# A change to a kernel

A Trainium2 kernel in Tile. Each change is traced through the code before it is run; then its result is given, and at the end why.

## The inputs

From the reference program:

~~~python
D_MODEL = 1024
BATCH = 1
SEQ = 1024
DEPTH = 2
DEC_BATCH = 1
DEC_SEQ = 32
PAST_LEN = 256
CHUNK = 64
N_A = DEPTH // 2
N_B = DEPTH - N_A
POOL_WINDOWS = (2, 4, 8, 16)
POOL_GROUP = D_MODEL // 8
POOL_WIDTH = 4 * POOL_GROUP
POOL_HIST = max(POOL_WINDOWS) - 1
N_DIFF_HEADS = 4
DIFF_HEAD_DIM = D_MODEL // 16
DIFF_V_DIM = 2 * DIFF_HEAD_DIM
DIFF_Q_WIDTH = N_DIFF_HEADS * 2 * DIFF_HEAD_DIM
DIFF_OUT_WIDTH = N_DIFF_HEADS * DIFF_V_DIM
N_MEM = 256
N_MEM_HEADS = 4
MEM_HEAD_DIM = D_MODEL // 8
MEM_WIDTH = N_MEM_HEADS * MEM_HEAD_DIM
MIX_IN = POOL_WIDTH + MEM_WIDTH
MIX_OUT = POOL_WIDTH + MEM_WIDTH
D_FF = 4 * D_MODEL
Q_BLOCK = 128
EPS = 1e-6
kernel_name = "yoco_pool_diffattn_streaming_step"
_drawn_inputs = setup_inputs
def setup_inputs(seed: int = 0) -> dict:
    key = jax.random.key(seed)
    ks = iter(jax.random.split(key, 32))
    f32 = jnp.float32
    nrm = lambda shape, s=1.0: jax.random.normal(next(ks), shape, f32) * s
    gain = lambda shape: 1.0 + 0.05 * jax.random.normal(next(ks), shape, f32)
    return {
        "x_prompt": nrm((BATCH, SEQ, D_MODEL)),
        "x_sample": nrm((DEC_BATCH, DEC_SEQ, D_MODEL)),
        "mem_prompt": nrm((BATCH, N_MEM, D_MODEL)),
        "cache_k": nrm((DEC_BATCH, PAST_LEN, N_DIFF_HEADS, DIFF_V_DIM)),
        "cache_v": nrm((DEC_BATCH, PAST_LEN, N_DIFF_HEADS, DIFF_V_DIM)),
        "cache_mem_k": nrm((DEPTH, DEC_BATCH, N_MEM, N_MEM_HEADS, MEM_HEAD_DIM)),
        "cache_mem_v": nrm((DEPTH, DEC_BATCH, N_MEM, N_MEM_HEADS, MEM_HEAD_DIM)),
        "state_pool": nrm((N_A, DEC_BATCH, POOL_HIST, POOL_WIDTH)),
        "g_attn": gain((DEPTH, D_MODEL)),
        "w_in": nrm((DEPTH, D_MODEL, MIX_IN), D_MODEL ** -0.5),
        "w_out": nrm((DEPTH, MIX_OUT, D_MODEL), MIX_OUT ** -0.5),
        "g_mem": gain((DEPTH, D_MODEL)),
        "w_mem_kv": nrm((DEPTH, D_MODEL, 2 * MEM_WIDTH), D_MODEL ** -0.5),
        "g_ffn": gain((DEPTH, D_MODEL)),
        "w_ff1": nrm((DEPTH, D_MODEL, D_FF), D_MODEL ** -0.5),
        "w_ff2": nrm((DEPTH, D_FF, D_MODEL), D_FF ** -0.5),
        "w_pool": nrm((N_A, 4, POOL_GROUP, POOL_GROUP), POOL_GROUP ** -0.5),
        "pool_scale": gain((N_A, POOL_WIDTH)),
        "lambda_qk": nrm((N_B, 4, DIFF_HEAD_DIM), 0.1),
        "g_subln": gain((N_B, DIFF_V_DIM)),
        "g_kv": gain((D_MODEL,)),
        "w_kv": nrm((D_MODEL, 2 * N_DIFF_HEADS * DIFF_V_DIM), D_MODEL ** -0.5),
        "g_final": gain((D_MODEL,)),
    }
def setup_inputs(seed=0):
    import zlib
    import numpy as np
    out = dict(_drawn_inputs(seed))
    spreads = {}
    factors = {'g_subln': 4.257}
    for name, (base, spread) in spreads.items():
        noise = np.random.default_rng([zlib.crc32(name.encode()), seed]).standard_normal(out[name].shape)
        drawn = base * np.exp(spread * noise) if base else spread * noise
        out[name] = __import__('jax').numpy.asarray(drawn.astype(out[name].dtype))
    for name, factor in factors.items():
        out[name] = (out[name] * factor).astype(out[name].dtype)
    return out
~~~

## The kernel

This version passes the check below. Parts that the changes do not touch are left out, as marked.

~~~python
import math
from contextlib import ExitStack
import numpy as np
import concourse.bass as bass
import concourse.tile as tile
from concourse import mybir
F32 = mybir.dt.float32
F32R = mybir.dt.float32r
AF = mybir.ActivationFunctionType
ALU = mybir.AluOpType
AX = mybir.AxisListType
D = 1024
SEQ = 1024
NS = 32
NT = SEQ + NS
GW = 352
# ... lines 17 to 22 left out
SC_MEM = 128.0 ** -0.5
SC_DIFF = 64.0 ** -0.5
NB = 16
YOFF = 896
GA, GM, GF, GKV, GFIN, PSC, GSUB = 0, 16, 32, 48, 56, 64, 68
class Kern:
    def __init__(self, ctx, tc, t):
        self.ctx, self.tc, self.nc, self.t = ctx, tc, tc.nc, t
    def mm3(self, ps, ah, al, bh, bl, first, last):
        mm = self.nc.tensor.matmul
        mm(ps, lhsT=ah, rhs=bh, start=first, stop=False)
        mm(ps, lhsT=ah, rhs=bl, start=False, stop=False)
        mm(ps, lhsT=al, rhs=bh, start=False, stop=last)
# ... lines 36 to 57 stand in the diff
    def g_dense(self, ps, W, g):
        hi, lo = W
        for c in range(C):
            self.mm3(ps, hi[:, c, :], lo[:, c, :], self.xh[g][:, c, :], self.xl[g][:, c, :],
                     c == 0, c == C - 1)
            yield 0.45
    def stile(self):
        return self.sctile()[:, :512]
    def mmtile(self):
        return self.psum.tile([128, 512], F32, tag="mm", name="mm", bufs=2)
    def dntile(self):
        return self.psum.tile([128, 512], F32, tag="dn", name="dn", bufs=2)
    def sctile(self):
        return self.psum.tile([128, 1024], F32, tag="sc", name="sc", bufs=2)
    def alloc_x(self, g):
        h = self.xpool.tile([128, C, GW], F32R, tag=f"xh{g}", name=f"xh{g}")
        l = self.xpool.tile([128, C, GW], F32R, tag=f"xl{g}", name=f"xl{g}")
        self.xh[g], self.xl[g] = h, l
# ... lines 76 to 83 left out
    def rstd(self, acc, n, pool, r, tile=None, tags=(("rs_a", 1), ("rs_y", 1))):
        nc = self.nc
        N = r.shape[-1]
        ps = (tile or self.stile)()[:, :N]
        nc.tensor.matmul(ps, lhsT=self.ones, rhs=acc, start=True, stop=True)
        a, y = [pool.tile([128, N], F32, tag=tag, name=tag, bufs=bufs) for tag, bufs in tags]
        eps = self.epsc
        nc.scalar.activation(y, ps, AF.Ln, bias=eps, scale=1.0 / n)
        nc.scalar.activation(a, ps, AF.Identity, bias=eps, scale=1.0 / n)
        nc.scalar.activation(y, y, AF.Exp, scale=-0.5)
        nc.scalar.activation(r, y, AF.Square)
        nc.vector.scalar_tensor_tensor(r, a, -0.5, r, ALU.mult, ALU.mult)
        nc.vector.scalar_tensor_tensor(r, r, 1.5, y, ALU.add, ALU.mult)
# ... lines 97 to 107 stand in the diff
        nc.scalar.preload_act_table_set("natural_log_exp_and_others")
        self.wpool = ctx.enter_context(tc.tile_pool(name="wpool", bufs=1))
        self.xpool = ctx.enter_context(tc.tile_pool(name="xpool", bufs=1))
        self.xh, self.xl, self.rs = [None] * NG, [None] * NG, [None] * NG
        b = self.base
        self.gains = b.tile([128, 69], F32, name="gains")
        nc.sync.dma_start(self.gains, t["gains"])
        self.ones = b.tile([128, 128], F32, name="ones")
        nc.vector.memset(self.ones, 1.0)
        self.epsc = b.tile([128, 1], F32, name="epsc")
        nc.vector.memset(self.epsc, EPS)
        self.kscr = [[self.dram.tile([128, 256], F32, name=f"kscr{l}{h}") for h in range(4)] for l in range(2)]
        self.vscr = [[self.dram.tile([128, 2, 128], F32, name=f"vscr{l}{h}") for h in range(4)] for l in range(2)]
        self.oscr = [[self.dram.tile([128, NT], F32, name=f"oscr{l}{c}") for c in range(8)] for l in range(2)]
        self.xscr = [self.dram.tile([128, C, GW], F32, name=f"xscr{g}") for g in range(NG)]
    def setup_late(self):
# ... lines 124 to 128 left out
        for i in range(0, 1152, 1024):
            n = min(1024, 1152 - i)
            dt = self.wpool.tile([128, 1024], F32, tag="wraw", name="dt", bufs=2)
            nc.sync.dma_start(dt[:, :n], t["dtab"][:, i:i + n])
            nc.gpsimd.tensor_copy(self.dtab[:, i:i + n], dt[:, :n])
        for h in range(4):
            nc.gpsimd.tensor_scalar(self.slid[:, h, :], self.ident, 8.0 * SLOPES[h], 1.0, ALU.mult, ALU.mult)
        lq = self.wpool.tile([128, 512], F32, tag="wraw", name="lq", bufs=2)
# ... lines 137 to 139 left out
        nc.vector.tensor_tensor(pr, lv[:, :, 0, :], lv[:, :, 1, :], ALU.mult)
# ... lines 141 to 145 left out
        nc.vector.tensor_scalar(self.lam, ex[:, 0:1], ex[:, 1:2], LAM_INIT, ALU.subtract, ALU.add)
        self.gsub = b.tile([128, 1], F32, name="gsub")
        nc.vector.tensor_scalar(self.gsub, self.gains[:, GSUB:GSUB + 1], 1.0 - LAM_INIT, None, ALU.mult)
# ... lines 149 to 153 left out
        acc = p.tile([128, 256], F32, tag="mks", name="macc", bufs=2)
        for c in range(C):
            self.sumsq_add(acc, self.mx[:, c, :], c == 0, p, 256, "mvs")
        self.rstd(acc, D, p, self.mr, None, (("mvs", 2), ("mvs", 2)))
    def mem_gain(self, l, p):
        nc = self.nc
        self.mh = p.tile([128, C, 256], F32R, tag="mh", name="mh")
        self.ml = p.tile([128, C, 256], F32R, tag="ml", name="ml")
        for c in range(C):
            k = GM + 8 * l + c
            g = self.gains[:, k:k + 1]
            nc.scalar.mul(self.mh[:, c, :], self.mx[:, c, :], g)
            nc.vector.scalar_tensor_tensor(self.ml[:, c, :], self.mx[:, c, :], g, self.mh[:, c, :].bitcast(F32),
# ... lines 167 to 173 stand in the diff
            yield 0.33
        s = p.tile([128, 256], F32, tag="mks", name="mks", bufs=2)
        nc.vector.tensor_tensor(s, ps, self.mr, ALU.mult)
        if j < 4:
            nc.sync.dma_start(t["mem_k"][l, j], s)
            nc.sync.dma_start(self.kscr[l][j], s)
            return
        yield 0.0
        pt = self.dntile()[:, :256]
        for a in range(2):
            nc.tensor.transpose(pt[:, 128 * a:128 * a + 128], s[:, 128 * a:128 * a + 128], self.ident)
        s2 = p.tile([128, 2, 128], F32, tag="mvs", name="mvs", bufs=2)
        nc.scalar.copy(s2.rearrange("p a b -> p (a b)"), pt)
        nc.sync.dma_start(t["mem_v"][l, j - 4], s2)
# ... lines 188 to 194 stand in the diff
        for g in range(NG):
            ps = self.dntile()[:, :GW]
            yield from self.g_dense(ps, W, g)
            qf = p.tile([128, GW], F32, tag="qf", name="qf", bufs=2)
            nc.vector.tensor_tensor(qf, ps, self.rs[g], ALU.mult)
            for a, lo, hi in ((0, 0, 512), (1, 512, SEQ)):
                lo, hi = max(lo, g * GW), min(hi, (g + 1) * GW)
                if lo < hi:
                    s = slice(lo - 512 * a, hi - 512 * a)
                    self.split(q[a][:, 0, s], q[a][:, 1, s], qf[:, lo - g * GW:hi - g * GW], nc.gpsimd)
            if g == NG - 1:
                nc.gpsimd.tensor_copy(qs[:, h, :], qf[:, GW - NS:])
        out[h] = q
    def mem_load_kv(self, l, h, p):
# ... lines 209 to 213 left out
        self.split(k[:, 0], k[:, 1], kr)
        vr = p.tile([128, 2, 128], F32, tag="mkr", name="mvr", bufs=1)
        nc.sync.dma_start(vr, self.vscr[l][h])
        self.split(v[:, 0], v[:, 1], vr)
        return k, v
    def mem_scores(self, p, kv, q, key):
        nc = self.nc
        k = kv[0]
        sc = self.sctile()
# ... lines 223 to 228 left out
        for i in range(4):
            v4 = pr[:, 256 * i:256 * i + 256]
            nc.gpsimd.tensor_scalar(v4, v4, rs[:, i:i + 1], 1.0, ALU.mult, ALU.mult)
# ... lines 232 to 234 left out
    def mem_values(self, l, h, half, p, kv, pr):
# ... lines 236 to 238 left out
        for a in range(2):
# ... lines 240 to 245 left out
            self.split(ph, pl, pt)
            parts.append((ph, pl))
# ... lines 248 to 255 left out
    def mem_sample(self, l, p, qs):
        nc, t = self.nc, self.t
        if l:
            kv = p.tile([128, 2, 4, 256], F32, tag="v", name="kvm", bufs=1)
            kc, vc = kv[:, 0], kv[:, 1].rearrange("p h (a e) -> p h a e", a=2)
        else:
            kc = self.qp.tile([128, 4, 256], F32, tag="q", name="mkc", bufs=self.nq)
            vc = self.qp.tile([128, 4, 2, 128], F32, tag="q", name="mvc", bufs=self.nq)
        nc.scalar.dma_start(kc, t["cmk"][l])
        nc.scalar.dma_start(vc, t["cmv"][l])
        yield from self.wait(3)
        sc = self.stile()
        for h in range(4):
            nc.tensor.matmul(sc[NS * h:NS * h + NS, :256], lhsT=qs[:, h, :], rhs=kc[:, h, :], start=True, stop=True)
        pr, rs = self.softmax(p, sc, 128, 1, 256, SC_MEM)
        nc.gpsimd.tensor_scalar(pr, pr, rs[:, 0:1], 1.0, ALU.mult, ALU.mult)
        yield from self.wait(4)
        pt = self.mmtile()[:, :256]
        for a in range(2):
            nc.tensor.transpose(pt[:, 128 * a:128 * a + 128], pr[:, 128 * a:128 * a + 128], self.ident)
        aT = p.tile([128, 256], F32, tag="aTh", name="msT", bufs=2)
        nc.scalar.copy(aT, pt)
        yield from self.wait(2)
        po = self.mmtile()[:, :128]
        for h in range(4):
            for a in range(2):
                b = 128 * a + NS * h
                nc.tensor.matmul(po[:, NS * h:NS * h + NS], lhsT=vc[:, h, a, :], rhs=aT[:, b:b + NS],
                                 start=a == 0, stop=a == 1)
        o = p.tile([128, 4, NS], F32, tag="os", name="oss", bufs=2)
        nc.scalar.copy(o.rearrange("p a b -> p (a b)"), po)
        for h in range(4):
            nc.sync.dma_start(self.oscr[l][4 + h][:, SEQ:], o[:, h, :])
        yield 0.6
    def mem_unit(self, l, p, fill, qq, sample):
        for h in range(4):
            kv = self.mem_load_kv(l, h, p)
            self.need(fill, qq, h)
            if h == 3:
                self.side.append(sample)
            for half in range(2):
                yield from self.backlog(1)
                yield from self.mem_scores(p, kv, qq[h][half], ("m", l, h, half))
                self.later(2, self.mem_values(l, h, half, p, kv, self.mem_pr))
    def until(self, key):
        while key not in self.done:
            yield None
    def wait(self, w):
        while w > 0:
            yield 1.0
            w -= 1.0
    def drive(self, units, fill, ratio):
        self.queue, self.side, self.round = [], [], 0
        for unit in units:
            while self.step(unit, fill, ratio):
                pass
        idle = iter(())
        while self.queue or self.side:
            self.step(idle, fill, ratio)
    def step(self, unit, fill, ratio):
        w = next(unit, None)
        alive = w is not None
        owed = w or 0.0
        while self.queue and self.queue[0][0] <= self.round:
            t = next(self.queue[0][1], None)
            if t is None:
                self.queue.pop(0)
                continue
            owed += t
            break
        for x in list(self.side):
            t = next(x, None)
            if t is None:
# ... lines 329 to 333 left out
        while owed > 0:
            t = next(fill, -1.0)
            if t is None or t < 0:
                break
            owed -= t
        return alive
    def backlog(self, n):
        while len(self.queue) > n:
            yield 0.3
    def later(self, rounds, gen):
        self.queue.append((self.round + rounds, gen))
    def need(self, fill, where, k):
        while k not in where:
            t = next(fill, 0.0)
            assert t is not None or k in where
    def softmax(self, p, sc, P, n, W, scale, tag="pA3"):
        nc = self.nc
        st = p.tile([128, 16], F32, tag="st", name="st", bufs=4)
        pr = p.tile([128, n * W], F32, tag=tag, name="pr", bufs=2)
        nc.vector.tensor_reduce(st[:P, 0:n], sc[:P, :n * W].rearrange("p (a b) -> p a b", a=n), AX.X, ALU.max)
        nc.vector.tensor_scalar(st[:P, 4:4 + n], st[:P, 0:n], -scale, None, ALU.mult)
        for i in range(n):
            s = slice(W * i, W * i + W)
            nc.scalar.activation(pr[:P, s], sc[:P, s], AF.Exp, bias=st[:P, 4 + i:5 + i], scale=scale,
                                 accum_out=st[:P, 8 + i:9 + i])
        nc.vector.reciprocal(st[:P, 12:12 + n], st[:P, 8:8 + n])
        return pr, st[:, 12:16]
    def pool_tile(self, g):
        nc, t = self.nc, self.t
        U = self.qp.tile([128, 30 + SEQ + NS], F32, tag="q", name="U", bufs=self.nq)
        nc.gpsimd.memset(U[:, 0:15], 0.0)
        nc.sync.dma_start(U[:, 15 + SEQ:30 + SEQ], t["hist"][g])
        return U
    def pool_dense(self, W, U, gg, tile=None):
        nc = self.nc
        ps = (tile or self.dntile)()[:, :GW]
        yield from self.g_dense(ps, W, gg)
        n = min(GW, SEQ - gg * GW)
# ... lines 372 to 383 stand in the diff
        E = 30 + SEQ + NS
        nc.sync.dma_start(t["pool_p"][g], U[:, SEQ:SEQ + 15])
        nc.sync.dma_start(t["pool_s"][g], U[:, SEQ + 15 + NS:])
        src = U
        for k in range(g + 1):
            lo, sh = (2 << k) - 1, 1 << k
            dst = self.qp.tile([128, E], F32, tag="q", name="S", bufs=self.nq)
            (nc.gpsimd if g else nc.vector).tensor_tensor(dst[:, lo:], src[:, lo:], src[:, lo - sh:E - sh], ALU.add)
            src = dst
        df = src
        e = p.tile([128, 16], F32, tag="edge", name="edge", bufs=1)
        nc.vector.tensor_tensor(e[:, :w], src[:, 15:15 + w], self.icnt[:, :w], ALU.mult)
        nc.vector.scalar_tensor_tensor(df[:, 15:15 + SEQ], src[:, 15:15 + SEQ], 1.0 / w, U[:, 15:15 + SEQ],
                                       ALU.mult, ALU.subtract)
        nc.vector.scalar_tensor_tensor(df[:, 30 + SEQ:], src[:, 30 + SEQ:], 1.0 / w, U[:, 30 + SEQ:],
                                       ALU.mult, ALU.subtract)
        nc.vector.tensor_tensor(df[:, 15:14 + w], e[:, :w - 1], U[:, 15:14 + w], ALU.subtract)
        dh = self.qp.tile([128, NT], F32R, tag="q", name="dh", bufs=self.nq)
        dl = self.qp.tile([128, NT], F32R, tag="q", name="dl", bufs=self.nq)
        self.split(dh[:, :SEQ], dl[:, :SEQ], df[:, 15:15 + SEQ])
        self.split(dh[:, SEQ:], dl[:, SEQ:], df[:, 30 + SEQ:])
        out[g] = (dh, dl)
    def pool_out(self, g, p, d):
        dh, dl = d
        nc = self.nc
        sc = self.gains[:, PSC + g:PSC + g + 1]
        for gg in range(NG):
            s = slice(gg * GW, (gg + 1) * GW)
            ps = self.mmtile()[:, :GW]
            self.mm3(ps, self.wph[:, g, :], self.wpl[:, g, :], dh[:, s], dl[:, s], True, True)
            o = p.tile([128, GW], F32, tag="os", name="po", bufs=2)
# ... lines 415 to 421 stand in the diff
            self.claim(p, (("qf", GW, 2), ("st", 16, 4), ("pA3", 1024, 2), ("aTh", 512, 2), ("aTl", 512, 2),
# ... lines 423 to 428 stand in the diff
                        pass
            wr = p.tile([128, 4, 128], F32, tag="pA3", name="wpr", bufs=2)
            self.wph = p.tile([128, 4, 128], F32R, name="wph")
            self.wpl = p.tile([128, 4, 128], F32R, name="wpl")
            nc.sync.dma_start(wr, t["w_pool"])
            self.split(self.wph, self.wpl, wr)
# ... lines 435 to 481 stand in the diff
        for g in range(NG):
            ps = self.dntile()[:, :GW]
# ... lines 484 to 490 stand in the diff
            yield from self.g_dense(ps, W, g)
            qf = p.tile([128, GW], F32, tag="qf", name="qf", bufs=2)
            nc.vector.tensor_tensor(qf, ps, self.rs[g], ALU.mult)
            lo, end = g * GW, min((g + 1) * GW, SEQ)
            if h:
                yield from self.until(("s", h - 1, (end - 1) // 256))
            while lo < end:
                n = lo // 256
                hi = min(end, 256 * (n + 1))
                s = slice(lo - 256 * n, hi - 256 * n)
                if len(Q) == n:
                    Q.append(self.qp.tile([128, 2, 2, 256], F32R, tag="q", name="Q", bufs=self.nq))
                q = Q[n]
                for c in range(2):
                    b = slice(64 * c, 64 * c + 64)
                    self.split(q[b, c, 0, s], q[b, c, 1, s], qf[b, lo - g * GW:hi - g * GW], nc.gpsimd)
                lo = hi
                if hi == 256 * (n + 1):
# ... lines 509 to 515 left out
    def diff_keys(self, h, d, p, smp):
# ... lines 517 to 520 left out
        for a in range(4):
# ... lines 522 to 524 left out
            nc.vector.tensor_tensor(KS[64:128, 0, s], kst[0:64, s], KSf[0:64, 0, s], ALU.subtract)
            nc.vector.tensor_tensor(KS[0:64, 1, s], kst[64:128, s], KSf[64:128, 1, s], ALU.subtract)
        d["KS"] = KS
        nc.gpsimd.tensor_copy(smp["k"][:, h, :], kst[:, SEQ:])
    def diff_vals(self, h, d, p, smp):
# ... lines 530 to 533 left out
        for b in range(2):
# ... lines 535 to 538 left out
            self.split(V[:, 0, 4 * b:4 * b + 4, :].rearrange("p a b -> p (a b)"),
# ... lines 540 to 546 left out
    def combine(self, p, P, W, p0, p1, r0, lr1):
        nc = self.nc
        nc.gpsimd.tensor_scalar(p1[:P, :W], p1[:P, :W], lr1, 1.0, ALU.mult, ALU.mult)
        nc.vector.scalar_tensor_tensor(p0[:P, :W], p0[:P, :W], r0, p1[:P, :W], ALU.mult, ALU.subtract)
    def diff_scores(self, h, pair, p, d, A):
        nc = self.nc
        Wk = 256 * (pair + 1)
        q = d["Q"][pair]
        KS = d["KS"]
        for i in (2 * pair, 2 * pair + 1):
# ... lines 557 to 559 left out
            for c in range(2):
                sc = self.sctile()
# ... lines 562 to 569 left out
                nc.vector.tensor_scalar(st[:, 2 + c:3 + c], st[:, c:c + 1], -SC_DIFF, None, ALU.mult)
                pr = p.tile([128, Wk], F32, tag="p1" if c else f"pA{2 + pair % 2}", name="pr", bufs=1 if c else 2)
                nc.scalar.activation(pr[:, :Wk], sc[:, :Wk], AF.Exp, bias=st[:, 2 + c:3 + c], scale=SC_DIFF,
                                     accum_out=st[:, 4 + c:5 + c])
                prs.append(pr)
                if c == 0:
                    yield 0.33 * (pair + 1)
            nc.vector.reciprocal(st[:, 6:8], st[:, 4:6])
            nc.vector.tensor_scalar(st[:, 7:8], st[:, 7:8], self.lam, None, ALU.mult)
            self.combine(p, 128, Wk, prs[0], prs[1], st[:, 6:7], st[:, 7:8])
            A.append(prs[0])
            if i % 2:
                self.done.add(("s", h, pair))
            yield 0.33 * (pair + 1)
    def diff_values(self, h, pair, p, d, A):
        nc = self.nc
        V = d["V"]
        nk = 2 * (pair + 1)
        po = None
        for kk in range(0, nk + 2, 2):
            if kk:
                if po is None:
# ... lines 592 to 596 left out
            if kk < nk:
# ... lines 598 to 605 left out
                self.split(ah, al, pt)
# ... lines 607 to 609 left out
        s = slice(256 * pair, 256 * pair + 256)
        self.side.append(self.subln(p, of, 256, lambda o: nc.sync.dma_start(self.oscr[1][h][:, s], o)))
        yield 0.6
    def subln(self, p, of, n, store):
# ... lines 614 to 616 left out
        yield from self.wait(2)
        r = p.tile([128, n], F32, tag="rs_r", name="rs_r", bufs=1)
        self.rstd(sq, 128, p, r, self.mmtile)
        nc.vector.scalar_tensor_tensor(of, of, self.gsub, r, ALU.mult, ALU.mult)
        store(of)
        yield 0.4
    def diff_sample(self, p, smp):
        nc, t = self.nc, self.t
        sc = self.sctile()
# ... lines 626 to 629 left out
        yield from self.wait(3)
# ... lines 631 to 642 left out
        nc.vector.tensor_scalar(rs[:, 1:2], rs[:, 1:2], self.lam, None, ALU.mult)
        self.combine(p, 128, 288, pr[:, 0:288], pr[:, 288:576], rs[:, 0:1], rs[:, 1:2])
        yield from self.wait(5)
# ... lines 646 to 652 left out
        yield from self.wait(2)
# ... lines 654 to 667 left out
        yield from self.subln(p, of, 128, store)
    def diff_unit(self, p, fill, dd, smp):
        for h in range(4):
            self.need(fill, dd, h)
            d = dd[h]
            self.diff_keys(h, d, p, smp)
            if h:
                yield from self.wait(2)
            self.later(0, self.diff_vals(h, d, p, smp))
            for pair in range(4):
                A = []
                yield from self.backlog(2)
                yield from self.diff_scores(h, pair, p, d, A)
                self.later(3, self.diff_values(h, pair, p, d, A))
        self.side.append(self.diff_sample(p, smp))
    def mix1(self):
        self.nq, self.nmk = 4, 1
        with self.tc.tile_pool(name="att1", bufs=1, reuse_waits="tile") as p, \
                ExitStack():
            dd, qq = {}, {}
# ... lines 688 to 693 left out
            qs = p.tile([128, 4, NS], F32, name="mqs")
            self.claim(p, (("ks", 2048, 1), ("kst", NT, 1), ("vst", NT, 1), ("pA2", 768, 2),
                           ("p1", 1024, 1), ("v", 2048, 1)))
            fill = self.fill1(p, dd, qq, smp, qs)
            self.drive([self.diff_unit(p, fill, dd, smp), self.mem_unit(1, p, fill, qq, self.mem_sample(1, p, qs))], fill, 0.8)
    def fill1(self, p, dd, qq, smp, qs):
        for h in range(4):
            yield from self.diff_project(h, p, dd, smp)
        gates = [[("s", 3, 1)], [("s", 3, 3)], [("m", 1, 0, 1)], [("m", 1, 1, 1)]]
        for h in range(4):
            yield from self.mem_project(1, h, p, qq, qs, gates[h])
    def tail(self, l):
        nc, t = self.nc, self.t
        with self.tc.tile_pool(name=f"ff{l}", bufs=1, reuse_waits="tile") as p:
            xin = t["xT"] if l == 0 else self.xscr
            with self.tc.tile_pool(name=f"out{l}", bufs=1, reuse_waits="tile") as po:
                po.tile([128, 1900], F32, name="pad")
                o = [po.tile([128, 8, GW], F32, name=f"o{g}") for g in range(NG)]
                for cs in (range(7), range(7, 8)):
                    for g in range(NG):
                        for c in cs:
                            nc.sync.dma_start(o[g][:, c, :], self.oscr[l][c][:, g * GW:(g + 1) * GW])
                for g in range(NG):
                    self.alloc_x(g)
                    for c in range(8):
                        self.take(o[g][:, c, :], g, c)
                x = [p.tile([128, C, GW], F32, name=f"x{g}") for g in range(NG)]
                acc = [p.tile([128, GW], F32, name=f"acc{g}") for g in range(NG)]
                self.claim(p, (("sq", GW, 2), ("relu", GW, 2), ("h2f", GW, 2)))
                for g in range(NG):
                    nc.sync.dma_start(x[g][:, 0:3], xin[g][:, 0:3])
# ... lines 725 to 741 stand in the diff
    def ff(self, l, p, ph, x, acc):
        nc, t = self.nc, self.t
        h2 = self.ff1(l, 0, p, ph)
        for b in range(NB - 1):
# ... lines 746 to 753 stand in the diff
                for j in range(8):
                    ps = self.mmtile()[:, :GW]
                    for i, row in enumerate(rows):
                        self.mm3(ps, W[i][0][:, j, :], W[i][1][:, j, :], row[g][0], row[g][1],
                                 i == 0, i == len(rows) - 1)
                    xj = x[g][:, j, :]
                    nc.vector.tensor_tensor(xj, xj, ps, ALU.add)
                    if last:
                        self.sumsq_add(acc[g], xj, j == 0, p)
                    if last and l == 0:
                        self.take(xj, g, j)
                    elif last:
                        k = GFIN + j
                        nc.scalar.mul(xj, xj, self.gains[:, k:k + 1])
                if last:
                    r = self.new_rs(g)
                    self.rstd(acc[g], D, p, r)
                    if l == 0:
                        nc.sync.dma_start(self.xscr[g], x[g])
                    else:
                        for c in range(C):
                            xc = x[g][:, c, :]
                            (nc.gpsimd if c % 3 == 2 else nc.vector).tensor_tensor(xc, xc, r, ALU.mult)
                            nc.sync.dma_start(t["y"][g, :, c], xc)
            h2 = nxt
    def ff1(self, l, b, p, ph):
# ... lines 780 to 786 stand in the diff
                self.dense(ps, W, g)
                u = p.tile([128, GW], F32, tag="relu", name="relu", bufs=2)
                nc.vector.scalar_tensor_tensor(u, ps, 0.0, self.rs[g], ALU.max, ALU.mult)
                f = p.tile([128, GW], F32, tag="h2f", name="h2f", bufs=2)
                nc.scalar.activation(f, u, AF.Square)
                hi = ph.tile([128, GW], F32R, tag="h2h", name="h2h", bufs=12)
                lo = ph.tile([128, GW], F32R, tag="h2l", name="h2l", bufs=12)
                self.split(hi, lo, f, nc.gpsimd)
                row.append((hi, lo))
            out.append(row)
        return out
    def x_dma(self, g, xg):
        nc, t = self.nc, self.t
        for a in range(4):
            nc.sync.dma_start(xg[:, 2 * a:2 * a + 2], t["xT"][g, :, 2 * a:2 * a + 2])
# ... lines 802 to 808 stand in the diff
        for c in range(C):
            if c % 2 == 0:
                self.sumsq_add(acc, xg[:, c, :], c == 0, p)
            else:
                sq = p.tile([128, GW], F32, tag="sqp", name="sqp", bufs=2)
                nc.gpsimd.tensor_tensor(sq, xg[:, c, :], xg[:, c, :], ALU.mult)
                nc.vector.tensor_tensor(acc, acc, sq, ALU.add)
        self.rstd(acc, D, p, self.new_rs(g))
    def start(self):
# ... lines 818 to 845 stand in the diff
def _tables():
    ident = np.eye(128, dtype=np.float32)
    pidx = np.arange(128)[:, None]
    y = np.arange(1152)[None, :] - YOFF
    dtab = -np.abs(pidx - y).astype(np.float32)
    vis = (y // 64) <= (pidx // 64)
    dtab = np.where(vis, dtab, np.float32(-2.0 ** 100)).astype(np.float32)
    dists = -np.abs(PAST + np.arange(NS)[:, None] - np.arange(PAST + NS)[None, :]).astype(np.float32)
    dists = np.concatenate([dists * np.float32(8.0 * s) for s in SLOPES])
    icnt = np.broadcast_to((1.0 / np.arange(1, 17, dtype=np.float32)).astype(np.float32), (128, 16))
    return {"ident": ident, "dtab": dtab, "dists": dists, "icnt": np.ascontiguousarray(icnt)}
def _pack_in(w):
    d, n = w.shape
# ... lines 859 to 864 left out
def kernel(**inputs):
    import concourse.bacc as bacc
    from concourse.bass_utils import run_bass_kernel_spmd
# ... lines 868 to 871 left out
    arr["gains"] = _cols(a["g_attn"], a["g_mem"], a["g_ffn"], a["g_kv"], a["g_final"], a["pool_scale"], a["g_subln"])
    arr["lam"] = a["lambda_qk"].reshape(256)
    arr["w_in"] = np.concatenate([_pack_in(a["w_in"][l]) for l in range(2)])
    arr["w_out"] = np.concatenate([_pack_in(a["w_out"][l]) for l in range(2)])
    arr["w_mem"] = np.concatenate([_pack_in(a["w_mem_kv"][l]) for l in range(2)])
    arr["w_kv"] = _pack_in(a["w_kv"])
    arr["w_ff1"] = np.concatenate([_pack_in(a["w_ff1"][l]) for l in range(2)])
    arr["w_ff2"] = a["w_ff2"].reshape(64, 128, D)
# ... lines 880 to 909 left out
~~~

## The check

Each version is built for the chip and then run in the instruction-level simulator with its race detector on. The run must end, and the outputs must be finite and agree with the reference within bounds. A version can fail by a data race, a semaphore race, a deadlock, NaN or inf, wrong values, a read of memory that it has not written, or a refusal by the build. The simulator fills memory that was never written with NaN and refuses most reads of bytes that still belong to an earlier tile. Tile gives a tile its slot at its first write; tiles of one tag take their slots in the order in which the code first writes them, while other ready work may be reordered; a deadlock over slots is found when the kernel is built.

## Change 1, to the kernel above

~~~diff
--- before.py
+++ after.py
@@ -36,22 +36,63 @@
     def split(self, hi, lo, src, lo_eng=None):
         self.nc.scalar.copy(hi, src)
         (lo_eng or self.nc.vector).tensor_tensor(lo, src, hi.bitcast(F32), ALU.subtract)
-    def prep_load(self, src):
-        raw = self.wpool.tile([128, 8, 128], F32, tag="wraw", name="wraw", bufs=2)
-        self.nc.sync.dma_start(raw.rearrange("p a b -> p (a b)"), src)
-        return raw
-    def prep(self, src, gcol=None, lo_eng=None, raw=None):
-        nc = self.nc
-        if raw is None:
-            raw = self.prep_load(src)
+    def weights(self):
+        t, v, g = self.t, self.nc.vector, self.nc.gpsimd
+        for k in (0, 1, 2, 3):
+            yield t["w_in"][k], None, v if k == 0 else g
+        for j in range(8):
+            yield t["w_mem"][j], None, v
+        yield t["w_in"][4], None, g
+        yield t["w_in"][5], None, g
+        for j in range(4):
+            yield t["w_mem"][8 + j], None, v
+        yield t["w_in"][6], None, g
+        yield t["w_in"][7], None, g
+        for j in range(4, 8):
+            yield t["w_mem"][8 + j], None, v
+        for l in range(2):
+            if l:
+                for h in range(4):
+                    yield t["w_kv"][h], GKV, g
+                    yield t["w_kv"][4 + h], GKV, g
+                    yield t["w_in"][8 + h], GA + 8, g
+                for h in range(4):
+                    yield t["w_in"][12 + h], GA + 8, g
+            for j in range(8):
+                yield t["w_out"][8 * l + j], None, g
+            yield from ((t["w_ff1"][32 * l + i], None, g) for i in range(2))
+            for b in range(NB - 1):
+                yield from ((t["w_ff1"][32 * l + 2 * b + 2 + i], None, g) for i in range(2))
+                n = 4 if b == NB - 2 else 2
+                yield from ((t["w_ff2"][32 * l + 2 * b + i], None, g) for i in range(n))
+    def weight_load(self):
+        w = next(self.wlist, None)
+        if w is not None:
+            raw = self.wpool.tile([128, 8, 128], F32, tag="wraw", name="wraw", bufs=2)
+            self.nc.sync.dma_start(raw.rearrange("p a b -> p (a b)"), w[0])
+            self.wraw.append((raw,) + w[1:])
+    def weight_split(self):
+        nc = self.nc
+        if not self.wraw:
+            self.weight_load()
+        if not self.wraw:
+            return
+        raw, gcol, eng = self.wraw.pop(0)
         if gcol is not None:
             g = self.gains[:, gcol:gcol + 8].unsqueeze(2).broadcast_to([128, 8, 128])
-            (lo_eng or nc.gpsimd).tensor_tensor(raw, raw, g, ALU.mult)
+            nc.gpsimd.tensor_tensor(raw, raw, g, ALU.mult)
         hi = self.wpool.tile([128, 8, 128], F32R, tag="whi", name="whi", bufs=4)
         lo = self.wpool.tile([128, 8, 128], F32R, tag="wlo", name="wlo", bufs=4)
         nc.scalar.copy(hi, raw)
-        (lo_eng or nc.gpsimd).tensor_tensor(lo, raw, hi.bitcast(F32), ALU.subtract)
-        return hi, lo
+        eng.tensor_tensor(lo, raw, hi.bitcast(F32), ALU.subtract)
+        self.wready.append((hi, lo))
+    def weight(self):
+        while len(self.wready) < 1 + self.ahead:
+            n = len(self.wready)
+            self.weight_split()
+            if len(self.wready) == n:
+                break
+        return self.wready.pop(0)
     def dense(self, ps, W, g):
         for _ in self.g_dense(ps, W, g):
             pass
@@ -97,11 +138,19 @@
     def new_rs(self, g):
         self.rs[g] = self.xpool.tile([128, GW], F32, tag=f"rs{g}", name=f"rs{g}")
         return self.rs[g]
-    def take(self, x, g, c):
-        self.split(self.xh[g][:, c, :], self.xl[g][:, c, :], x, self.nc.gpsimd if c % 2 else self.nc.vector)
+    def take(self, x, g, c, gcol=None):
+        h, lo = self.xh[g][:, c, :], self.xl[g][:, c, :]
+        if gcol is None:
+            self.split(h, lo, x, self.nc.gpsimd if c % 2 else self.nc.vector)
+            return
+        gain = self.gains[:, gcol + c:gcol + c + 1]
+        self.nc.scalar.mul(h, x, gain)
+        self.nc.vector.scalar_tensor_tensor(lo, x, gain, h.bitcast(F32), ALU.mult, ALU.subtract)
     def setup(self):
         nc, t, ctx, tc = self.nc, self.t, self.ctx, self.tc
         self.done = set()
+        self.pu = {}
+        self.wlist, self.wraw, self.wready, self.ahead = self.weights(), [], [], 1
         self.base = ctx.enter_context(tc.tile_pool(name="base", bufs=1))
         self.psum = ctx.enter_context(tc.tile_pool(name="psum", bufs=1, space=bass.MemoryType.PSUM))
         self.dram = ctx.enter_context(tc.tile_pool(name="dram", bufs=1, space=bass.MemoryType.DRAM))
@@ -167,7 +216,7 @@
                                            ALU.mult, ALU.subtract)
     def mem_kv(self, l, j, p):
         nc, t = self.nc, self.t
-        hi, lo = self.prep(t["w_mem"][8 * l + j], None, nc.vector)
+        hi, lo = self.weight()
         ps = self.dntile()[:, :256]
         for c in range(C):
             self.mm3(ps, hi[:, c, :], lo[:, c, :], self.mh[:, c, :], self.ml[:, c, :], c == 0, c == C - 1)
@@ -188,7 +237,7 @@
         nc.sync.dma_start(self.vscr[l][j - 4], s2)
     def mem_project(self, l, h, p, out, qs, gate=()):
         nc = self.nc
-        W = self.prep(self.t["w_in"][8 * l + 4 + h], GA + 8 * l)
+        W = self.weight()
         for key in gate:
             yield from self.until(key)
         q = [self.qp.tile([128, 2, 512], F32R, tag="q", name="mq", bufs=self.nq) for a in range(2)]
@@ -372,12 +421,12 @@
         nc.vector.tensor_tensor(U[:, 15 + gg * GW:15 + gg * GW + n], ps[:, :n], self.rs[gg][:, :n], ALU.mult)
         if n < GW:
             nc.vector.tensor_tensor(U[:, 30 + SEQ:], ps[:, n:], self.rs[gg][:, n:], ALU.mult)
-    def pool_project(self, g, p, out):
-        W = self.prep(self.t["w_in"][g], GA)
+    def pool_project(self, g, p):
+        W = self.weight()
         U = self.pool_tile(g)
         for gg in range(NG):
             yield from self.pool_dense(W, U, gg)
-        self.pool_diff(g, p, U, out)
+        self.pu[g] = U
     def pool_diff(self, g, p, U, out):
         nc, t = self.nc, self.t
         w = 2 << g
@@ -415,7 +464,7 @@
             nc.scalar.mul(o, ps, sc)
             nc.sync.dma_start(self.oscr[0][g][:, s], o)
             yield 0.45
-    def mix0(self, W, U):
+    def mix0(self, U):
         nc, t = self.nc, self.t
         with self.tc.tile_pool(name="att0", bufs=1, reuse_waits="tile") as p:
             qs = p.tile([128, 4, NS], F32, name="mqs")
@@ -423,6 +472,7 @@
                            ("mkr", 256, 1), ("mk", 512, 1), ("mv", 512, 1), ("os", 512, 2)))
             self.icnt = p.tile([128, 16], F32, name="icnt")
             nc.sync.dma_start(self.icnt, t["icnt"])
+            W = [self.weight() for _ in range(2)]
             for gg in range(NG):
                 for g in range(2):
                     for _ in self.pool_dense(W[g], U[g], gg, self.mmtile if g else self.dntile):
@@ -435,47 +485,52 @@
             dd, qq = {}, {}
             with self.tc.tile_pool(name="mem", bufs=1, reuse_waits="tile") as mp:
                 self.mem_load(mp)
-                for g in range(2):
-                    self.pool_diff(g, p, U[g], dd)
-                self.mix0_drive(p, mp, dd, qq, qs)
+                self.mix0_drive(p, mp, dd, qq, qs, U)
     def claim(self, p, tags):
         for tag, n, bufs in tags:
             p.tile([128, n], F32, tag=tag, name=tag, bufs=bufs)
-    def mix0_drive(self, p, mp, dd, qq, qs):
-        fill = self.fill0(p, mp, dd, qq, qs)
-        def pools():
-            for g in range(4):
-                self.need(fill, dd, g)
-                yield from self.wait(6 + g)
-                yield from self.pool_out(g, p, dd[g])
-        self.drive([pools(), self.mem_unit(0, p, fill, qq, self.mem_sample(0, p, qs))], fill, 1.3)
+    def mix0_drive(self, p, mp, dd, qq, qs, U):
+        fill = self.fill0(p, mp, dd, qq, qs, U)
+        self.drive([self.mem_unit(0, p, fill, qq, self.mem_sample(0, p, qs))], fill, 1.9)
         for w in fill:
             assert w is not None
-    def fill0(self, p, mp, dd, qq, qs):
+    def fill0(self, p, mp, dd, qq, qs, U):
+        self.pool_diff(0, p, U[0], dd)
+        yield from self.pool_project(2, p)
         self.mem_rstd(mp)
         self.mem_gain(0, mp)
-        yield from self.pool_project(2, p, dd)
-        for j in range(8):
+        yield from self.pool_out(0, p, dd[0])
+        self.pool_diff(1, p, U[1], dd)
+        yield from self.pool_project(3, p)
+        yield from self.pool_out(1, p, dd[1])
+        self.pool_diff(2, p, self.pu[2], dd)
+        for j in range(4):
             yield from self.mem_kv(0, j, mp)
-        yield from self.pool_project(3, p, dd)
+        yield from self.pool_out(2, p, dd[2])
+        self.pool_diff(3, p, self.pu[3], dd)
+        for j in range(4, 8):
+            yield from self.mem_kv(0, j, mp)
+        yield from self.pool_out(3, p, dd[3])
         yield from self.mem_project(0, 0, p, qq, qs)
         yield from self.mem_project(0, 1, p, qq, qs)
         self.mem_gain(1, mp)
-        for h in (2, 3):
-            for j in range(4):
-                yield from self.mem_kv(1, 4 * h - 8 + j, mp)
-            yield from self.mem_project(0, h, p, qq, qs, [("m", 0, h - 2, 0)])
+        for j in range(4):
+            yield from self.mem_kv(1, j, mp)
+        yield from self.mem_project(0, 2, p, qq, qs)
+        yield from self.mem_project(0, 3, p, qq, qs, [("m", 0, 0, 1)])
+        for j in range(4, 8):
+            yield from self.mem_kv(1, j, mp)
         self.setup_late()
     def diff_project(self, h, p, out, smp):
         nc, t = self.nc, self.t
-        W = self.prep(t["w_kv"][h], GKV)
+        W = self.weight()
         kst = p.tile([128, NT], F32, tag="kst", name="kst", bufs=1)
         for g in range(NG):
             ps = self.dntile()[:, :GW]
             yield from self.g_dense(ps, W, g)
             nc.vector.tensor_tensor(kst[:, g * GW:(g + 1) * GW], ps, self.rs[g], ALU.mult)
         nc.sync.dma_start(t["kT"][h], kst)
-        W = self.prep(t["w_kv"][4 + h], GKV)
+        W = self.weight()
         if h:
             yield from self.until(("v", h - 1))
         vst = p.tile([128, NT], F32, tag="vst", name="vst", bufs=1)
@@ -484,7 +539,7 @@
             yield from self.g_dense(ps, W, g)
             nc.vector.tensor_tensor(vst[:, g * GW:(g + 1) * GW], ps, self.rs[g], ALU.mult)
         nc.sync.dma_start(t["vT"][h], vst)
-        W = self.prep(t["w_in"][8 + h], GA + 8)
+        W = self.weight()
         Q = []
         for g in range(NG):
             ps = self.dntile()[:, :GW]
@@ -725,17 +780,22 @@
                 for g in range(NG):
                     nc.sync.dma_start(x[g][:, 3:8], xin[g][:, 3:8])
                 for js in ((0, 1, 2), (3, 4, 5), (6, 7)):
-                    W = {j: self.prep(t["w_out"][8 * l + j]) for j in js}
+                    W = {j: self.weight() for j in js}
                     for g in range(NG):
                         for j in js:
-                            ps = self.dntile()[:, :GW]
+                            k = 3 * g + j
+                            if js[0] == 0 and 2 <= k < 6:
+                                pair = self.sctile() if k % 2 == 0 else pair
+                                ps = pair[:, 512 * (k % 2):512 * (k % 2) + GW]
+                            else:
+                                ps = self.dntile()[:, :GW]
                             self.dense(ps, W[j], g)
                             nc.vector.tensor_tensor(x[g][:, j, :], x[g][:, j, :], ps, ALU.add)
                             self.sumsq_add(acc[g], x[g][:, j, :], j == 0, p)
                         if js[-1] == 7:
                             self.alloc_x(g)
                             for c in range(8):
-                                self.take(x[g][:, c, :], g, c)
+                                self.take(x[g][:, c, :], g, c, GF + 8 * l)
                             self.rstd(acc[g], D, p, self.new_rs(g))
             with self.tc.tile_pool(name=f"h2{l}", bufs=1, reuse_waits="tile") as ph:
                 self.ff(l, p, ph, x, acc)
@@ -746,8 +806,7 @@
             nxt = self.ff1(l, b + 1, p, ph)
             last = b == NB - 2
             rows = h2 + nxt if last else h2
-            f = 32 * l + 2 * b
-            W = [self.prep(t["w_ff2"][f + i]) for i in range(len(rows))]
+            W = [self.weight() for _ in rows]
             for g in range(NG):
                 if last and l == 0:
                     self.alloc_x(g)
@@ -780,7 +839,7 @@
         nc, t = self.nc, self.t
         out = []
         for i in range(2):
-            W = self.prep(t["w_ff1"][32 * l + 2 * b + i], GF + 8 * l)
+            W = self.weight()
             row = []
             for g in range(NG):
                 ps = self.dntile()[:, :GW]
@@ -802,7 +861,7 @@
     def x_split(self, g, xg):
         self.alloc_x(g)
         for c in range(C):
-            self.split(self.xh[g][:, c, :], self.xl[g][:, c, :], xg[:, c, :])
+            self.take(xg[:, c, :], g, c, GA)
     def x_rstd(self, g, xg, p):
         nc = self.nc
         acc = p.tile([128, GW], F32, name=f"acc{g}")
@@ -818,28 +877,28 @@
         nc, t, tc = self.nc, self.t, self.tc
         with tc.tile_pool(name="pre", bufs=1, reuse_waits="tile") as pre:
             x = [pre.tile([128, C, GW], F32, name=f"x{g}") for g in reversed(range(NG))][::-1]
-            raw = [self.prep_load(t["w_in"][0])]
+            self.weight_load()
             self.x_dma(0, x[0])
-            raw.append(self.prep_load(t["w_in"][1]))
+            self.weight_load()
             self.x_dma(1, x[1])
             self.x_dma(2, x[2])
             self.ident = self.base.tile([128, 128], F32, name="ident")
             nc.sync.dma_start(self.ident, t["ident"])
-            W = [self.prep(None, GA, nc.vector, raw[0])]
+            self.weight_split()
             self.x_split(0, x[0])
-            W.append(self.prep(None, GA, None, raw[1]))
+            self.weight_split()
             self.x_rstd(0, x[0], pre)
             self.x_split(1, x[1])
             self.x_rstd(1, x[1], pre)
             self.x_split(2, x[2])
             self.x_rstd(2, x[2], pre)
-        return W
     def run(self):
         self.setup()
         self.nq, self.nmk = 6, 1
         with self.tc.tile_pool(name="mq0", bufs=1, reuse_waits="tile") as self.qp:
             U = [self.pool_tile(g) for g in range(2)]
-            self.mix0(self.start(), U)
+            self.start()
+            self.mix0(U)
         self.tail(0)
         self.mix1()
         self.tail(1)
~~~

### Trace

1. The diff, hunk by hunk.
 - `prep_load`/`prep` become `weights`, `weight_load`, `weight_split`, `weight`: tags wraw (2), whi (4), wlo (4), one weight ahead.
 - `take` gains `gcol`; `setup` adds `pu`, `wlist`, `wraw`, `wready`, `ahead = 1`.
 - `mem_kv`, `mem_project`, `pool_project` draw from `weight()`; `pool_project` now keeps U in `self.pu`.
 - `mix0` draws two weights and no longer calls `pool_diff` itself.
 - `mix0_drive` drops the `pools()` unit; `fill0` takes over `pool_diff` and `pool_out` and has a new order.
 - `diff_project` draws from `weight()`.
 - `tail` draws from `weight()`, uses sc halves for four outputs, and scales x by GF.
 - `ff` and `ff1` draw from `weight()`.
 - `x_split` scales by GA; `start` loads and splits two weights.

2. Does the order of `weights()` match its consumers? `start` loads and splits w_in 0 and 1. The two draws of `mix0` give 0 and 1, with 2 split ahead. `fill0` takes pool 2, pool 3, mem_kv(0, 0..7) = w_mem 0..7, project 0 and 1 = w_in 4 and 5, mem_kv(1, 0..3) = w_mem 8..11, project 2 and 3 = w_in 6 and 7, then w_mem 12..15. That is the list. In `tail`, w_out 0..7, then ff1 rows 0 and 1. Block b=0 takes ff1 2 and 3, then ff2 0 and 1. Block b=14 takes ff1 30 and 31, then ff2 28..31. Layer 1 takes w_kv[h], w_kv[4+h], w_in[8+h] per h, then w_in[12+h]. All match. At the end `weight_load` finds nothing, the length stays equal, and `break` leaves one entry to pop.

3. Are the gains applied exactly once? Layer 0 w_in has None and `x_split` uses `take(..., GA)`. w_ff1 has None and `tail` uses `GF + 8 * l`, columns 32..47. In layer 1, `take(xj, g, j)` has no gain and the weights carry GKV and GA+8. The rstd sums are formed from unscaled x. The scaled form is `h = x*gain`, `lo = x*gain - h`, the same pair of operations as in `mem_gain`, on SBUF operands legal for both engines. This closes.

4. whi/wlo slots, 4 each. A group of three in `tail` plus one ahead is 4. A middle ff block is 2 plus 1. At b=14 of layer 0, `W = [self.weight() for _ in rows]` draws four, and the fourth draw also splits w_kv[0]: five pairs for four slots. Is this a cycle? The fifth pair's first write waits for the last matmul on the first pair. Those matmuls need rows h2 and nxt, mm PSUM and the Vector adds, none of which read the fifth pair or a later tile of that tag. Other ready work may be reordered around the waiting copy, so the printed lines show no cycle. Lines such as `sumsq_add` are left out, so a small doubt remains.

5. PSUM pairs in `tail`. For js (0,1,2), k = 3g+j runs 0..8. k=2 allocates a sc pair (columns 0..351), k=3 uses 512..863, k=4 allocates the second, k=5 uses its upper half. A 512-column fp32 half is one 2 KiB bank, so each group has its own bank. k=2 sets `pair` before k=3 reads it. This closes.

6. q slots, 6. U0 and U1 are written first. `pool_diff(0)` adds S, dh, dl: five live, then three. `pool_project(2)` makes four. `pool_out(0)` frees two. `pool_diff(1)` reaches at most six with U1, U2, two S, dh, dl, then three. U3 makes four. Pools 2 and 3 repeat this with fewer U tiles. Nothing here exceeds the slots before the mem queries.

7. Which work did the removed `pools()` unit force early? In the earlier code the units were `[pools(), self.mem_unit(...)]`. `pools()` ran `self.need(fill, dd, g)` for g=0..3. dd[3] was set by `pool_project(3, p, dd)`, which stood after `for j in range(8): yield from self.mem_kv(0, j, mp)`. So all eight mem_kv(0, j), which write kscr[0] and vscr[0], had been emitted before `mem_unit` took its first step.

8. What comes first now? `mix0_drive` creates `fill` as a generator, which executes none of its body. It calls `self.drive([self.mem_unit(0, ...)], fill, 1.9)`. `drive` sets empty queues and calls `self.step(unit, fill, ratio)`, whose first line is `w = next(unit, None)`. That enters `mem_unit` with h=0, and its first statement is `kv = self.mem_load_kv(l, h, p)`. Only the next line is `self.need(fill, qq, h)`. The fill loop inside `step` comes later still.

9. Could `mem_load_kv` itself advance the fill? Its signature is `(l, h, p)`, it ends with `return k, v`, and it is called as a plain function. Its first lines are left out, but it is given no `fill`. Its printed lines include `nc.sync.dma_start(vr, self.vscr[l][h])`, followed by `self.split(v[:, 0], v[:, 1], vr)`.

10. Who writes vscr[0][0]? Only `mem_kv`, by `nc.sync.dma_start(self.vscr[l][j - 4], s2)` at l=0, j=4. `setup` creates the DRAM tile without a write. In the new `fill0`, j=4 lies in the second mem_kv loop, after `pool_diff(3, ...)`. Not one step of `fill0` has run at this read, and neither `mix0` nor `start` calls `mem_kv`. The load of vscr[0][0] is therefore traced before any write. The dependency record then has no producer for the read; it sees the later mem_kv store only as a write after a read. No semaphore can supply the missing data.

11. Later heads: for h=1 the need for qq[0] has already carried the fill past `mem_project(0, 0)`, so kscr[0][1] and vscr[0][1] are written before their load. In layer 1, all mem_kv(1, j) end inside `fill0`, and `for w in fill` drains it. The fault is confined to the first load of layer 0, head 0.

12. Weighing. The slot pressure of step 4 shows no cycle. Step 10 holds on every schedule, because it comes from trace order: the first step of the first unit reads a DRAM scratch tile that nothing has written. NaN in `mvr`, and then in head 0 of the memory attention, would be its consequence, but the unwritten read is met first. The forecast is a failure by a read of never-written memory.

Verdict before the run: it reads memory that it has not written, or goes out of bounds (chance of passing: 3 in 100).

### Result

The version produced NaN or inf.

~~~text
NonfiniteError: kscr00_76 has 32768 nan elements, 100%
~~~

## Trying a fix

Steps 7 to 10 found this fault. `kscr00_76` matches the scratch tile `kscr{l}{h}` with l=0, h=0; its 32768 elements are 128 x 256, and 100% NaN means that no byte was stored before `mem_load_kv(0, 0, p)`. The removed `pools()` unit had supplied the stores. The load in `mem_load_kv(0, 0, p)` must be preceded by them, here by tracing them before the entry into `drive`.

~~~diff
--- before.py
+++ after.py
@@ -492,4 +492,5 @@
     def mix0_drive(self, p, mp, dd, qq, qs, U):
         fill = self.fill0(p, mp, dd, qq, qs, U)
+        self.need(fill, qq, 0)
         self.drive([self.mem_unit(0, p, fill, qq, self.mem_sample(0, p, qs))], fill, 1.9)
         for w in fill:
~~~

`need(fill, qq, 0)` carries `fill0` through all eight `mem_kv(0, j)` and `mem_project(0, 0)`, which have no gate, so every layer 0 scratch store precedes its load. The same fill work already ran at the need inside `mem_unit`; only head 0's load moves behind it, with no new tile. The failing version was built, which eases the slot doubt of step 4. A wrong value hidden by the NaN remains the main risk, and a small one. Chance of passing: 88 in 100.

The patched version passed the check.

The run confirms that tracing the eight `mem_kv(0, j)` before `drive` removes the NaN, and that the hidden wrong value feared in the forecast is absent; the patched version was not run on a chip. It cures the fault and gives up nothing of the change: head 0's load now also follows `mem_project(0, 0)` in the trace. `mem_unit` itself still loads before its own `need`; putting that `need` first is another place to mend.

## Why change 1 failed

The rule comes from the check, whose simulator fills never-written memory with NaN: a DRAM scratch tile must be written by an earlier-traced instruction before it is loaded. Before the change, `self.need(fill, dd, g)` up to g=3 in `pools()` protected the loads of `mem_unit`.

A chip would be harmed too (not run): the load is traced before the store, so nothing makes it wait for the data, and head 0 would attend to old DRAM contents.

The trace in hindsight. The real cause was reached, though the run reports it as NaN found in the scratch tile. Steps 7, 8 and 10 decided it.

Step 12 forecast the wrong kind of failure, a read of never-written memory: the run counts it as NaN, by a `NonfiniteError`. It is right that the unwritten read is met before any NaN in `mvr`, since the message names the scratch tile itself.

Steps 9 and 10 follow `vscr`, because the key load is left out; the tile that the message names has `mem_kv` at j=0 as its writer. The `vscr[0][0]` load has the same fault.

Step 6 is false in "with fewer U tiles" for pool 2: U2 and U3 are both held at `pool_diff(2)`, as many as at `pool_diff(1)`; only pool 3 has fewer. The slot count still holds.

The slot doubt of step 4 is settled for the simulator: the patched version keeps those five pairs in four slots and passes. No second fault was named.

To carry over. When a change removes a driven unit whose `need` calls advanced a shared generator, find the first step of the unit that now runs first, and check that every scratch tile it loads has already been written in trace order.
